# A change to a kernel

A Trainium2 kernel in Tile. Each change is traced through the code before it is run; then its result is given, and at the end why.

## The inputs

From the reference program:

~~~python
D_MODEL = 1024
BATCH = 1
SEQ = 256
DEPTH = 2
RET_HEADS = 4
RET_DK = 64
RET_DV = 128
RET_CHUNK = 128
ROPE_BASE = 10000.0
POOL_GROUPS = 4
POOL_DIM = 128
POOL_WINDOWS = (2, 4, 8, 16)
GDN_HEADS = 4
GDN_DK = 128
GDN_DV = 128
GDN_CONV = 4
GDN_CHUNK = 64
BRANCH_W = 512
N_BRANCH = 3
MOE_GROUPS = 4
MOE_EXPERTS_PER_GROUP = 4
MOE_TOP_K = 2
MOE_HIDDEN = 512
N_EXPERTS = MOE_GROUPS * MOE_EXPERTS_PER_GROUP
DEEPNORM_ALPHA = (2 * DEPTH) ** 0.25
DEEPNORM_BETA = (8 * DEPTH) ** -0.25
LN_EPS = 1e-5
RMS_EPS = 1e-6
IN_SIZES = (RET_HEADS * RET_DK, RET_HEADS * RET_DK, RET_HEADS * RET_DV, RET_HEADS * RET_DV,
            POOL_GROUPS * POOL_DIM,
            GDN_HEADS * GDN_DK, GDN_HEADS * GDN_DK, GDN_HEADS * GDN_DV, GDN_HEADS * GDN_DV,
            GDN_HEADS, GDN_HEADS,
            N_BRANCH * D_MODEL)
IN_COLS = sum(IN_SIZES)
kernel_name = "hybrid_retention_pool_gdn_hiermoe_deepnorm"
~~~

The reference program's inputs, by name, type and shape:

~~~text
x: float32 [1, 256, 1024]
w_in: float32 [2, 1024, 7176]
pool_w: float32 [2, 4, 128, 128]
pool_scale: float32 [2, 512]
conv_w: float32 [2, 4, 1536]
A_log: float32 [2, 4]
dt_bias: float32 [2, 4]
gdn_norm_w: float32 [2, 128]
w_branch: float32 [2, 3, 512, 1024]
w_out: float32 [2, 1024, 1024]
ln1_g: float32 [2, 1024]
ln1_b: float32 [2, 1024]
router_coarse_w: float32 [2, 1024, 4]
router_coarse_b: float32 [2, 4]
router_fine_w: float32 [2, 1024, 16]
router_fine_b: float32 [2, 16]
w_gate: float32 [2, 16, 1024, 512]
w_up: float32 [2, 16, 1024, 512]
w_down: float32 [2, 16, 512, 1024]
ln2_g: float32 [2, 1024]
ln2_b: float32 [2, 1024]
~~~

## The kernel

This version passes the check below. Parts that the changes do not touch are left out, as marked.

~~~python
import math
from contextlib import ExitStack
import numpy as np
import concourse.bass as bass
import concourse.tile as tile
from concourse import mybir
from concourse._compat import with_exitstack
F32 = mybir.dt.float32
F32R = mybir.dt.float32r
I32 = mybir.dt.int32
BF16 = mybir.dt.bfloat16
AF = mybir.ActivationFunctionType
ALU = mybir.AluOpType
AX = mybir.AxisListType
ET = mybir.EngineType
PSUM = bass.MemoryType.PSUM
P = 128
T = 256
D = 1024
# ... lines 20 to 24 left out
SLOTS = 32
NE = 16
BIG = 1e30
COL = {"rqk": 0, "rv": 512, "rg": 1024, "pu": 1536, "gq": 2048, "gk": 2560, "gv": 3072, "gz": 3584,
       "ba": 4096, "gate": 4104}
GROUPS = (0, 2, 1, 3)
# ... lines 31 to 45 left out
def make_consts():
# ... lines 47 to 63 left out
    for w in WINDOWS:
        cnt = np.minimum(t + 1, w)
# ... lines 66 to 84 left out
def trunk(ctx: ExitStack, tc: tile.TileContext, x, w_in, pool_w, pool_scale, conv_w, A_log, dt_bias, gdn_norm_w,
# ... lines 86 to 89 left out
    cpool = ctx.enter_context(tc.tile_pool(name="cpool", bufs=1))
# ... lines 91 to 93 left out
    pg_ = ctx.enter_context(tc.tile_pool(name="pg", bufs=1, space=PSUM))
    uid = [0]
    def mk(shape, tag, dt=F32, bufs=1, pool_=None):
        uid[0] += 1
        return (pool_ or pool).tile(shape, dt, tag=tag, name=f"{tag}_{uid[0]}", bufs=bufs)
    def ps_a():
        return mk([P, 512], "a", bufs=4, pool_=pa)
    turn = [0]
    def ps_t():
        turn[0] += 1
        if turn[0] > 0 and turn[0] % 4 == 0:
            return mk([P, 512], "g", bufs=1, pool_=pg_)
        return mk([P, 512], "t", bufs=3, pool_=pt)
    def ps4():
        return ps_t().rearrange("p (h i) -> p h i", h=4)
    def ps2():
        return ps_t().rearrange("p (h i) -> p h i", h=2)
    def page(tag, dt=F32, bufs=1, n=1024):
        return mk([P, n], tag, dt, bufs)
    def h4(t):
        return t.rearrange("p (h i) -> p h i", h=4)
# ... lines 115 to 117 left out
        if name in dbg:
            nc.gpsimd.dma_start(dbg[name], ap)
    def small(tag, shape, dt=F32, bufs=1):
        return mk(shape, "s_" + tag, dt, bufs)
    xt = cpool.tile([P, 2, D], F32, name="xt")
    cst = cpool.tile([P, DENSE_0], F32, name="cst")
    for b in range(2):
        nc.sync.dma_start(xt[:, b, :], x[0, b * P:(b + 1) * P, :])
        if b == 0:
# ... lines 127 to 132 stand in the diff
            return cst[:, o:o + w]
        if o < DENSE_1:
            return Mb[8][:, o - DENSE_0:o - DENSE_0 + w]
        return Mb[9][:, o - DENSE_1:o - DENSE_1 + w]
    ident, lt, maskd, tri, ones = C("ident"), C("lt"), C("maskd"), C("tri"), C("ones")
    sel8, selr, sel4 = C("sel8"), C("selr"), C("sel4")
    mlev = C("mlev").rearrange("p (l i) -> p l i", l=6)
    iota = C("iota")
    band0 = C("band")[:, 0:1024].rearrange("p (g t) -> p g t", g=4)
    band1 = C("band")[:, 1024:1536].rearrange("p (g t) -> p g t", g=4)
    decay = C("decay").rearrange("p (h t) -> p h t", h=4)
    cosb = C("cos").rearrange("p (b f) -> p b f", b=2)
    sinb = C("sin").rearrange("p (b f) -> p b f", b=2)
# ... lines 146 to 158 left out
    ring = list(R)
    def unit(src, cond=None):
        r = ring.pop(0)
        ring.append(r)
        view = r.rearrange("p (a b) -> p a b", a=src.shape[1])
        if cond is None:
            nc.sync.dma_start(view, src)
        else:
            nc.sync.dma_start(view, src, cond=cond)
        return view
    def rows(ap2):
        return ap2.rearrange("(p k) c -> p k c", p=P)
    def kp(ap2):
        return ap2.rearrange("(k p) c -> p k c", p=P)
    last_pow = [None]
# ... lines 174 to 177 left out
        last_pow[0] = nc.gpsimd.tensor_tensor(r, ve, C("mhalf")[:, 0:n], op=ALU.pow)
        return r
    def layer_norm(b, halves, g_bc, b_bc):
# ... lines 181 to 196 left out
        if b == 0:
            s = slice(512, 1024)
            nc.scalar.activation(xt[:, b, s], halves[1], AF.Identity, bias=nmr, scale=r)
            nc.gpsimd.tensor_mul(xt[:, b, s], xt[:, b, s], g_bc[:, s])
            nc.gpsimd.tensor_add(xt[:, b, s], xt[:, b, s], b_bc[:, s])
    def bcast(t, src, n):
        nc.gpsimd.dma_start(t[:, 0:n], src.to_broadcast([P, n]))
        return t[:, 0:n]
    def transpose_rows(src, b, evac):
        s = src.rearrange("p (c k) -> p k c", k=8)
        for q in range(2):
            p = ps4()
            for j in range(4):
                nc.tensor.transpose(p[:, j, :], s[:, 4 * q + j, :], ident)
            evac(p, slice(4 * q, 4 * q + 4), slice(b * P, (b + 1) * P))
    def split_evac(hi, lo):
        def f(p, ks, ts_):
            nc.scalar.copy(hi[:, ks, ts_], p)
# ... lines 215 to 222 stand in the diff
        return wh, wl
    def mm3(acc, hi, lo, wh, wl, first, last):
        nc.tensor.matmul(acc, hi, wh, start=first, stop=False)
        nc.tensor.matmul(acc, lo, wh, start=False, stop=False)
        nc.tensor.matmul(acc, hi, wl, start=False, stop=last)
    def mh(t):
        return t[:, None, :].to_broadcast([P, 4, P])
    def flat(v):
# ... lines 231 to 238 stand in the diff
            acc = [ps_a(), ps_a()]
            for hf in range(2):
                u = unit(rows(w_in[l])[:, 4 * hf:4 * hf + 4, c0:c0 + 512])
                for q in range(2):
                    wh, wl = split_w(flat(u[:, 2 * q:2 * q + 2, :]))
                    for kk in range(2):
                        k = 4 * hf + 2 * q + kk
                        s = slice(kk * 512, kk * 512 + 512)
                        for b in range(2):
                            mm3(acc[b], xh[:, k, tbs[b]], xl[:, k, tbs[b]], wh[:, s], wl[:, s], k == 0, k == 7)
# ... lines 249 to 255 stand in the diff
                load_prep()
            if ci == 2:
                nc.sync.dma_start(Mb[8][:, 0:DENSE_1 - DENSE_0], consts[:, DENSE_0:DENSE_1])
                nc.sync.dma_start(Mb[9][:, 0:CONST_W - DENSE_1], consts[:, DENSE_1:CONST_W])
            for hp in range(2):
                p = ps2()
                for hh in range(2):
                    h = 2 * hp + hh
                    for b in range(2):
                        nc.tensor.transpose(p[:, hh, tbs[b]], tok[:, b, h * P:(h + 1) * P], ident)
                for hh in range(2):
                    h = 2 * hp + hh
# ... lines 268 to 279 left out
        def sm(tag, shape=None):
# ... lines 281 to 320 left out
        for s, src in ((0, K), (1, Q)):
# ... lines 322 to 330 left out
        for hh in range(2):
# ... lines 332 to 341 left out
        brk, rqs = sm("brk"), sm("rqs")
# ... lines 343 to 350 left out
        pg = ps_t()[:, 0:8]
        nc.tensor.matmul(pg, lt, g.rearrange("p b h -> p (b h)"), start=True, stop=True)
        nc.vector.tensor_copy(gp.rearrange("p b h -> p (b h)"), pg)
        for b in range(2):
            gb = ps4()
# ... lines 356 to 408 left out
        for lev in range(1, 6):
            for b in range(2):
                ul = h4(page("ul", bufs=2, n=512))
# ... lines 412 to 415 left out
                zs = h4(page("zs", bufs=2, n=512))
# ... lines 417 to 440 left out
        for b in range(2):
            po = ps4()
            vn = h4(page("ul", bufs=2, n=512))
            for c in range(2):
# ... lines 445 to 466 left out
                else:
                    last = 64 * c + 63
                    for h in range(4):
                        nc.vector.scalar_tensor_tensor(Sst[:, h, :], Sst[:, h, :], E[:, b, h, last:last + 1],
                                                       p[:, h, :], op0=ALU.mult, op1=ALU.add)
            junk = page("t2", bufs=2, n=512)
            for h in range(4):
                nc.scalar.activation(GO[:, b, h, :], po[:, h, :], AF.Identity, scale=rqs[:, b, h:h + 1])
                nc.scalar.activation(junk[:, 0:P], GO[:, b, h, :], AF.Square, accum_out=oss[:, b, h:h + 1])
        nc.vector.tensor_scalar_mul(oss, oss, 1.0 / P)
        orr = rstd_of(oss.rearrange("p b h -> p (b h)"), 8, RMS_EPS, "orr")
        orr = orr.rearrange("p (b h) -> p b h", b=2)
        dump(f"gdn_o{l}", GO)
        mixed = [None, None]
        def new_y():
            return mk([P, 4, T], "yh", F32R), mk([P, 4, T], "yl", F32R)
        def lift(r, yh, yl):
# ... lines 484 to 490 stand in the diff
                    nc.scalar.activation(gates[b][:, half * 512:half * 512 + 512], acc[b], AF.Sigmoid)
            acc = [[ps_a(), ps_a()], [ps_a(), ps_a()]]
            us = [unit(kp(w_branch[l, r])[:, 2 * hf:2 * hf + 2, :]) for hf in range(2)]
            for half in range(2):
                s = slice(half * 512, half * 512 + 512)
                ws = [split_w(u[:, :, s], 512) for u in us]
                order = [(k, b) for k in range(2) for b in range(2)] + [(k, b) for b in range(2) for k in (2, 3)]
                for k, b in order:
                    wh, wl = ws[k // 2]
                    c = slice(k % 2 * 512, k % 2 * 512 + 512)
                    mm3(acc[b][half], yh[:, k, tbs[b]], yl[:, k, tbs[b]], wh[:, c], wl[:, c], k == 0, k == 3)
                for b in range(2):
                    if first:
                        nc.vector.tensor_tensor(mixed[b][:, s], acc[b][half], gates[b][:, s], op=ALU.mult)
                    else:
                        nc.vector.tensor_tensor(gates[b][:, s], acc[b][half], gates[b][:, s], op=ALU.mult)
                        (nc.gpsimd if r == 0 else nc.vector).tensor_add(mixed[b][:, s], mixed[b][:, s], gates[b][:, s])
        def transpose_y(src, b, yh, yl):
            p = ps4()
            for h in range(4):
                nc.tensor.transpose(p[:, h, :], src[:, h, :], ident)
# ... lines 512 to 518 stand in the diff
        rv = bh4(Mb[7][:, 0:1024])
        for b in range(2):
            nc.scalar.copy(rv[:, b], h4(acc[b]))
        rot = Mb[6][:, 0:1024].rearrange("p (b c) -> p b c", b=2)
        qkT = Mb[6][:, 1024:2048].rearrange("p (j t) -> p j t", j=4)
        for b in range(2):
            src = rtok[:, b, :].rearrange("p (h s f) -> p h s f", h=8, s=2)
            dst = rot[:, b, :].rearrange("p (h s f) -> p h s f", h=8, s=2)
            xc = page("t2", bufs=2, n=512).rearrange("p (h s f) -> p h s f", h=8, s=2)
            xs = page("t2", bufs=2, n=512).rearrange("p (h s f) -> p h s f", h=8, s=2)
            nc.gpsimd.tensor_mul(xc, src, cosb[:, b, None, None, :].to_broadcast([P, 8, 2, 32]))
            nc.gpsimd.tensor_mul(xs, src, sinb[:, b, None, None, :].to_broadcast([P, 8, 2, 32]))
            nc.vector.tensor_sub(dst[:, :, 0, :], xc[:, :, 0, :], xs[:, :, 1, :])
            nc.vector.tensor_add(dst[:, :, 1, :], xs[:, :, 0, :], xc[:, :, 1, :])
            p = ps4()
# ... lines 534 to 538 left out
        for hh in range(2):
# ... lines 540 to 549 left out
        for b in range(2):
# ... lines 551 to 555 left out
            nc.scalar.copy(ro[:, b], p)
# ... lines 557 to 559 left out
        rrs = rstd_of(rmv[:, :, 1], 8, LN_EPS, "rrs")
        acc = proj(COL["rg"])
        sg = bh4(Mb[6][:, 1024:2048])
        for b in range(2):
            nc.scalar.activation(sg[:, b], h4(acc[b]), AF.Silu)
        for b in range(2):
            for h in range(4):
                nc.vector.tensor_scalar(ro[:, b, h, :], ro[:, b, h, :], rmv[:, 4 * b + h, 0:1],
                                        rrs[:, 4 * b + h:4 * b + h + 1], op0=ALU.subtract, op1=ALU.mult)
# ... lines 569 to 575 stand in the diff
        nc.gpsimd.dma_start(pw, pool_w[l].rearrange("g c d -> c g d"))
        pT = sc0
        yh, yl = new_y()
        for q in range(2):
            p = ps2()
            for gg in range(2):
                gi = 2 * q + gg
                gs = slice(gi * P, (gi + 1) * P)
                nc.tensor.matmul(p[:, gg, 0:P], pu[:, 0, gs], band0[:, gi, 0:P], start=True, stop=True)
                nc.tensor.matmul(p[:, gg, P:T], pu[:, 0, gs], band0[:, gi, P:T], start=True, stop=False)
                nc.tensor.matmul(p[:, gg, P:T], pu[:, 1, gs], band1[:, gi, :], start=False, stop=True)
            nc.vector.tensor_copy(pT[:, 2 * q:2 * q + 2, :], p)
            p = ps2()
            for gg in range(2):
                gi = 2 * q + gg
                nc.tensor.matmul(p[:, gg, :], pw[:, gi, :], pT[:, gi, :], start=True, stop=True)
            for gg in range(2):
                gi = 2 * q + gg
# ... lines 594 to 598 left out
        yh, yl = new_y()
        for b in range(2):
            transpose_y(ro[:, b], b, yh, yl)
        lift(0, yh, yl)
        acc = proj(COL["gz"])
        nwb = bcast(sm("row", [P, P]), gdn_norm_w[l:l + 1, :], P)
        nwz = Dm
        for b in range(2):
            nc.scalar.activation(nwz[:, b], h4(acc[b]), AF.Silu)
            nc.gpsimd.tensor_mul(nwz[:, b], nwz[:, b], mh(nwb))
            for h in range(4):
                nc.vector.scalar_tensor_tensor(GO[:, b, h, :], GO[:, b, h, :], orr[:, b, h:h + 1], nwz[:, b, h, :],
                                               op0=ALU.mult, op1=ALU.mult)
        yh, yl = new_y()
        for b in range(2):
            transpose_y(GO[:, b], b, yh, yl)
# ... lines 615 to 626 stand in the diff
            ws = [split_w(u[:, kk, :]) for kk in range(2)]
            order = [(kk, b) for kk in range(2) for b in range(2)] if u4 < 3 else [(kk, b) for b in range(2) for kk in range(2)]
            for kk, b in order:
                k = 2 * u4 + kk
                wh, wl = ws[kk]
                for half in range(2):
                    s = slice(half * 512, half * 512 + 512)
                    mm3(acc[b][half], mxh[:, k, tbs[b]], mxl[:, k, tbs[b]], wh[:, s], wl[:, s], k == 0, k == 7)
        for b in range(2):
            for half in range(2):
                s = slice(half * 512, half * 512 + 512)
                nc.vector.scalar_tensor_tensor(xt[:, b, s], xt[:, b, s], ALPHA, acc[b][half], op0=ALU.mult, op1=ALU.add)
            layer_norm(b, [xt[:, b, 0:512], xt[:, b, 512:1024]], lng, lnb)
        dump(f"x1_{l}", xt)
        wr = small("wsm", [P, 8, 32])
        nc.vector.memset(wr, 0.0)
        nc.gpsimd.dma_start(wr[:, :, 0:4], rows(rc_w[l]))
        nc.gpsimd.dma_start(wr[:, :, 4:20], rows(rf_w[l]))
        rbn, rb = small("rbn", [P, 20]), small("rb", [P, 20])
        nc.gpsimd.dma_start(rbn[:, 0:4], rc_b[l:l + 1, :].to_broadcast([P, 4]))
        nc.gpsimd.dma_start(rbn[:, 4:20], rf_b[l:l + 1, :].to_broadcast([P, 16]))
# ... lines 648 to 654 stand in the diff
            transpose_rows(xt[:, b, :], b, ev32)
        p = ps_t()
        for i in range(2):
            for j in range(4):
                k = 4 * i + j
                nc.tensor.matmul(p[32 * j:32 * j + 32, 0:T], wr[:, k, :], xT[:, k, :],
                                 start=i == 0, stop=i == 1, tile_position=(0, 32 * j))
        part = page("zs", bufs=2, n=512)
        nc.vector.tensor_copy(part[:, 0:T], p[:, 0:T])
        plg = ps_t()[:, 0:40].rearrange("p (b c) -> p b c", b=2)
        for b in range(2):
            routed = nc.tensor.matmul(plg[:, b, :], part[:, tbs[b]], selr, start=True, stop=True)
        lg = small("lg", [P, 2, 20])
        nc.vector.tensor_tensor(lg, plg, rb[:, None, :].to_broadcast([P, 2, 20]), op=ALU.add)
        acc = [[ps_a(), ps_a()], [ps_a(), ps_a()]]
        aid = small("row", [P, P])
        nc.gpsimd.tensor_scalar_mul(aid, ident, ALPHA)
        def start_acc(b, after):
            with tc.issue_after(after.ins):
# ... lines 674 to 685 stand in the diff
        other = lg5[:, :, None, :].to_broadcast([P, 10, 4, 4])
        own = lg5[:, :, :, None].to_broadcast([P, 10, 4, 4])
        ge, gt = (page("ul", bufs=2, n=160).rearrange("p (b x) -> p b x", b=2) for _ in range(2))
        beat = small("beat", [P, 2, 5, 4])
        nc.vector.tensor_tensor(ge.rearrange("p b (g e o) -> p (b g) e o", g=5, e=4), other, own, op=ALU.is_ge)
        nc.vector.tensor_tensor(gt.rearrange("p b (g e o) -> p (b g) e o", g=5, e=4), other, own, op=ALU.is_gt)
        nc.vector.tensor_tensor(ge, ge, C("before")[:, None, :].to_broadcast([P, 2, 80]), op=ALU.mult)
        nc.vector.tensor_tensor(ge, ge, gt, op=ALU.max)
        nc.vector.tensor_reduce(beat.rearrange("p b g e -> p (b g e)"),
                                ge.rearrange("p b (x o) -> p (b x) o", o=4), axis=AX.X, op=ALU.add)
        ohg = small("ohg", [P, 2, 4])
        nc.vector.tensor_scalar(ohg, beat[:, :, 0, :], 0.0, None, op0=ALU.is_equal)
        fine = beat[:, :, 1:5, :]
        og = ohg[:, :, :, None].to_broadcast([P, 2, 4, 4])
        sel = small("sel", [P, 2, 4, 4], BF16)
        for b in range(2):
            nc.vector.scalar_tensor_tensor(sel[:, b].rearrange("p e g -> p g e"), fine[:, b], 1.5, og[:, b],
                                           op0=ALU.is_lt, op1=ALU.mult)
        sel = sel.rearrange("p b e g -> p (b e g)")
        pp = ps_t()[:, 0:48]
        nc.tensor.matmul(pp[:, 0:32], trib, sel, start=True, stop=False)
# ... lines 707 to 734 stand in the diff
        e2, w1 = small("e2", [P, 2]), small("w1", [P, 2])
        for b in range(2):
            nc.vector.scalar_tensor_tensor(oh1[:, b], fine[:, b], 0.0, og[:, b], op0=ALU.is_equal, op1=ALU.mult)
            nc.vector.scalar_tensor_tensor(oh2[:, b], fine[:, b], 1.0, og[:, b], op0=ALU.is_equal, op1=ALU.mult)
        nc.vector.tensor_reduce(mx, lg[:, :, 0:4], axis=AX.X, op=ALU.max)
        nc.vector.tensor_sub(dif, oh2, oh1)
        nc.vector.tensor_sub(ce, lg[:, :, 0:4], b4(mx))
        nc.vector.tensor_mul(dif, dif, lg[:, :, 4:20].rearrange("p b (g e) -> p b g e", g=4))
        nc.scalar.activation(ce, ce, AF.Exp)
        nc.vector.tensor_reduce(e2, dif.rearrange("p b g e -> p b (g e)"), axis=AX.X, op=ALU.add)
        nc.vector.tensor_reduce(pg, ce, axis=AX.X, op=ALU.add)
        nc.scalar.activation(e2, e2, AF.Exp)
        nc.vector.reciprocal(pg, pg)
        nc.vector.tensor_scalar_add(w1, e2, 1.0)
        nc.vector.reciprocal(w1, w1)
        nc.vector.tensor_mul(w1, w1, pg)
        nc.vector.tensor_mul(e2, e2, w1)
        comb = small("comb", [P, 2, 4, 4])
        for b in range(2):
            nc.vector.tensor_scalar_mul(oh1[:, b], oh1[:, b], w1[:, b:b + 1])
        for b in range(2):
            nc.vector.scalar_tensor_tensor(comb[:, b].rearrange("p e g -> p g e"), oh2[:, b], e2[:, b:b + 1], oh1[:, b],
# ... lines 757 to 951 stand in the diff
    for b in range(2):
        nc.sync.dma_start(out[0, b * P:(b + 1) * P, :], xt[:, b, :])
_INS = ["x", "w_in", "pool_w", "pool_scale", "conv_w", "A_log", "dt_bias", "gdn_norm_w", "w_branch", "w_out",
        "ln1_g", "ln1_b", "router_coarse_w", "router_coarse_b", "router_fine_w", "router_fine_b",
        "w_gate", "w_up", "w_down", "ln2_g", "ln2_b"]
_OUTS = [((1, T, D), "float32")]
def kernel(**inputs):
    import concourse.bacc as _bacc
    from concourse.bass_utils import run_bass_kernel_spmd as _run
# ... lines 961 to 963 left out
    for name in _INS + ["consts"]:
        a = np.ascontiguousarray(inputs[name])
        arrays[f"in_{name}_dram"] = a
        args.append(nc.dram_tensor(f"in_{name}_dram", a.shape, mybir.dt.from_np(a.dtype), kind="ExternalInput").ap())
    for i, (shape, dtype) in enumerate(_OUTS):
        dt = mybir.dt.from_np(np.dtype(dtype))
        args.append(nc.dram_tensor(f"out_{i}_dram", shape, dt, kind="ExternalOutput").ap())
# ... lines 971 to 974 left out
~~~

## The check

Each version is built for the chip and then run in the instruction-level simulator with its race detector on. The run must end, and the outputs must be finite and agree with the reference within bounds. A version can fail by a data race, a semaphore race, a deadlock, NaN or inf, wrong values, a read of memory that it has not written, or a refusal by the build. The simulator fills memory that was never written with NaN and refuses most reads of bytes that still belong to an earlier tile. Tile gives a tile its slot at its first write; tiles of one tag take their slots in the order in which the code first writes them, while other ready work may be reordered; a deadlock over slots is found when the kernel is built.

## Change 1, to the kernel above

~~~diff
--- before.py
+++ after.py
@@ -127,6 +127,16 @@
             nc.sync.dma_start(cst[:, 0:FIRST_W], consts[:, 0:FIRST_W])
     R = [mk([P, 2048], f"R{i}") for i in range(5)]
     Mb = [mk([P, 2048], f"M{i}") for i in range(10)]
+    X1, X2, T16, W0, W1 = (mk([P, 2048], n) for n in ("X1", "X2", "T16", "W0", "W1"))
+    W2 = mk([P, 1024], "W2")
+    whs = [W0[:, 0:1024], W0[:, 1024:2048], W2]
+    wls = [W1[:, 0:1024], W1[:, 1024:2048]]
+    toks = [T16[:, 0:1024], T16[:, 1024:2048]]
+    def nxt(slots, dt=F32):
+        slots.append(slots.pop(0))
+        return slots[-1] if dt is F32 else slots[-1].bitcast(dt)
+    def rr_(t):
+        return t.rearrange("p (k t) -> p k t", k=8).bitcast(F32R)
     def C(name):
         o, w = CONST[name]
         if o < DENSE_0:
@@ -215,8 +225,8 @@
             nc.vector.tensor_sub(lo[:, ks, ts_], p, hi[:, ks, ts_])
         return f
     def split_w(src, n=None):
-        wh = mk([P, 1024], "wh", F32R, 3)
-        wl = mk([P, 1024], "wl", F32R, 2)
+        wh = nxt(whs, F32R)
+        wl = nxt(wls, F32R)
         h, lo = (wh, wl) if n is None else (w.rearrange("p (k n) -> p k n", n=n) for w in (wh, wl))
         nc.scalar.copy(h, src)
         nc.vector.tensor_sub(lo, src, h)
@@ -231,8 +241,7 @@
         return v.rearrange("p a b -> p (a b)")
     tbs = [slice(0, P), slice(P, T)]
     for l in range(DEPTH):
-        xh = mk([P, 8, T], "xh", F32R)
-        xl = mk([P, 8, T], "xl", F32R)
+        xh, xl = rr_(X1), rr_(X2)
         for b in range(2):
             transpose_rows(xt[:, b, :], b, split_evac(xh, xl))
         def proj(c0):
@@ -249,7 +258,7 @@
             return acc
         def gdn_conv(which, ci, cv):
             acc = proj(COL[which])
-            tok = page("tok", bufs=2).rearrange("p (b c) -> p b c", b=2)
+            tok = nxt(toks).rearrange("p (b c) -> p b c", b=2)
             for b in range(2):
                 nc.scalar.copy(tok[:, b, :], acc[b])
             if l == 0 and ci == 1:
@@ -484,7 +493,7 @@
             first = mixed[0] is None
             if first:
                 mixed[:] = [page(f"mix{b}") for b in range(2)]
-            gates = [page("tok", bufs=2) for b in range(2)]
+            gates = [nxt(toks) for b in range(2)]
             for half in range(2):
                 acc = proj(COL["gate"] + r * 1024 + half * 512)
                 for b in range(2):
@@ -512,7 +521,7 @@
             nc.scalar.copy(yh[:, :, tbs[b]], p)
             nc.vector.tensor_sub(yl[:, :, tbs[b]], p, yh[:, :, tbs[b]])
         acc = proj(COL["rqk"])
-        rtok = page("tok", bufs=2).rearrange("p (b c) -> p b c", b=2)
+        rtok = nxt(toks).rearrange("p (b c) -> p b c", b=2)
         for b in range(2):
             nc.scalar.copy(rtok[:, b, :], acc[b])
         acc = proj(COL["rv"])
@@ -569,7 +578,7 @@
             nc.gpsimd.tensor_mul(ro[:, b], ro[:, b], sg[:, b])
         dump(f"ret{l}", ro)
         acc = proj(COL["pu"])
-        pu = page("tok", bufs=2).rearrange("p (b c) -> p b c", b=2)
+        pu = nxt(toks).rearrange("p (b c) -> p b c", b=2)
         for b in range(2):
             nc.scalar.copy(pu[:, b, :], acc[b])
         pw = h4(page("t2", bufs=2, n=512))
@@ -615,12 +624,11 @@
         lift(2, yh, yl)
         for b in range(2):
             dump(f"mixed{l}_{b}", mixed[b])
-        mxh = mk([P, 8, T], "xh", F32R)
-        mxl = mk([P, 8, T], "xl", F32R)
+        mxh, mxl = rr_(X1), rr_(X2)
         for b in range(2):
             transpose_rows(mixed[b], b, split_evac(mxh, mxl))
-        lng = bcast(page("tok", bufs=2), ln1_g[l:l + 1, :], D)
-        lnb = bcast(page("tok", bufs=2), ln1_b[l:l + 1, :], D)
+        lng = bcast(nxt(toks), ln1_g[l:l + 1, :], D)
+        lnb = bcast(nxt(toks), ln1_b[l:l + 1, :], D)
         acc = [[ps_a(), ps_a()], [ps_a(), ps_a()]]
         for u4 in range(4):
             u = unit(rows(w_out[l])[:, 2 * u4:2 * u4 + 2, :])
@@ -648,7 +656,7 @@
         for at, g in enumerate(GROUPS):
             nc.gpsimd.tensor_copy(rb[:, at:at + 1], rbn[:, g:g + 1])
             nc.gpsimd.tensor_copy(rb[:, 4 + 4 * at:8 + 4 * at], rbn[:, 4 + 4 * g:8 + 4 * g])
-        xT = mk([P, 8, T], "xh")
+        xT = X1.rearrange("p (k t) -> p k t", k=8)
         def ev32(p, ks, ts_):
             nc.scalar.copy(xT[:, ks, ts_], p)
         for b in range(2):
@@ -674,12 +682,6 @@
                 for half in range(2):
                     nc.tensor.matmul(acc[b][half], aid, xt[:, b, half * 512:half * 512 + 512], start=True, stop=False)
         start_acc(0, routed)
-        xth = [mk([P, D], "wh", F32R, 3) for b in range(2)]
-        xtl = [mk([P, D], "wl", F32R, 2) for b in range(2)]
-        for b in range(2):
-            nc.scalar.copy(xth[b], xt[:, b, :])
-            with tc.issue_after(last_pow[0].ins):
-                nc.gpsimd.tensor_sub(xtl[b], xt[:, b, :], xth[b])
         def b4(t):
             return t[:, :, None].to_broadcast([P, 2, 4])
         lg5 = lg.rearrange("p b (g e) -> p (b g) e", g=5)
@@ -707,28 +709,35 @@
         nc.tensor.matmul(pp[:, 16:32], onesb, sel[:, 0:16], start=False, stop=True)
         nc.tensor.matmul(pp[:, 32:48], onesb, sel[:, 0:16], start=True, stop=False)
         counted = nc.tensor.matmul(pp[:, 32:48], onesb, sel[:, 16:32], start=False, stop=True)
-        start_acc(1, counted)
         pos = small("pos", [P, 2, 16])
         nc.vector.scalar_tensor_tensor(pos.rearrange("p b e -> p (b e)"), pp[:, 0:32], 1.0, sel, op0=ALU.add, op1=ALU.mult)
-        G = mk([P, 2, NE, SLOTS], "wh", F32R, 3)
-        for b in range(2):
-            nc.vector.tensor_tensor(G[:, b], pos[:, b, :, None].to_broadcast([P, NE, SLOTS]),
-                                    iota[:, None, 0:SLOTS].to_broadcast([P, NE, SLOTS]), op=ALU.is_equal)
+        def quad_slots(q):
+            G = mk([P, 2, 4, SLOTS], "t2", F32, 2)
+            for b in range(2):
+                nc.vector.tensor_tensor(G[:, b], pos[:, b, 4 * q:4 * q + 4, None].to_broadcast([P, 4, SLOTS]),
+                                        iota[:, None, 0:SLOTS].to_broadcast([P, 4, SLOTS]), op=ALU.is_equal)
+            return [G[:, b].rearrange("p e s -> p (e s)") for b in range(2)]
+        xks = [xt[:, b, :].rearrange("p (c k) -> p k c", k=8) for b in range(2)]
+        xgs = [X1[:, 1024 * i:1024 * i + 1024].rearrange("p (k s) -> p k s", k=8) for i in range(2)]
+        def gather(dst, picks, ks, turns):
+            p = ps_t()
+            width = dst.shape[2]
+            view = p[:, 0:len(ks) * width].rearrange("p (k s) -> p k s", s=width)
+            for i, k in enumerate(ks):
+                for b in range(2):
+                    done = nc.tensor.matmul(view[:, i, :], xks[b][:, k, :], picks[b], start=b == 0, stop=b == 1)
+            if turns % 2:
+                nc.vector.tensor_copy(dst[:, ks[0]:ks[-1] + 1, :], view)
+            else:
+                nc.scalar.copy(dst[:, ks[0]:ks[-1] + 1, :], view)
+            return done
+        Gq = quad_slots(0)
         cnt = small("cnt", [P, 16], I32)
         nc.vector.tensor_copy(cnt, pp[:, 32:48])
-        turn[0] += 1
-        xg = [mk([P, 4, NE * SLOTS], "xl"), mk([P, 4, NE * SLOTS], "xh")]
-        for k in range(8):
-            p = ps_t()
-            for b in range(2):
-                for i, xx in enumerate((xth[b], xtl[b])):
-                    nc.tensor.matmul(p, xx.rearrange("p (c k) -> p k c", k=8)[:, k, :],
-                                     G[:, b].rearrange("p e s -> p (e s)"), start=b + i == 0, stop=b + i == 2)
-            if k % 2:
-                nc.scalar.copy(xg[k // 4][:, k % 4, :], p)
-            else:
-                nc.vector.tensor_copy(xg[k // 4][:, k % 4, :], p)
-        scratch = page("t2", bufs=2, n=128)
+        for i in range(4):
+            done = gather(xgs[0], Gq, [2 * i, 2 * i + 1], i)
+        start_acc(1, done)
+        scratch = page("zs", bufs=2, n=512)[:, 0:128]
         oh1, oh2, dif = (scratch[:, 32 * i:32 * i + 32].rearrange("p (b g e) -> p b g e", b=2, g=4)
                          for i in range(3))
         mx, ce, pg = small("mx", [P, 2]), small("ce", [P, 2, 4]), small("pg", [P, 2])
@@ -757,195 +766,214 @@
                                            op0=ALU.mult, op1=ALU.add)
         comb = comb.rearrange("p b e g -> p b (e g)")
         dump(f"comb{l}", comb)
-        def scatter(gT, ys, halves=(0, 1), last=False):
+        spv = nc.values_load_multi_w_load_instructions(cnt[0:1, :], engines=[ET.SP], min_val=0, max_val=T)[1]
+        dense_ring = list(ring)
+        ring[:] = [Mb[i] for i in (0, 1, 2, 3, 4, 8, 7, 9, 6, 5)] + ring + [W0, W1, X2, T16]
+        held = len(ring)
+        units = []
+        def expert_unit(i):
+            e, j = divmod(i, 6)
+            we_ = GROUPS[e % 4] * 4 + e // 4
+            if j < 4:
+                src = rows((w_up if j % 2 else w_gate)[l, we_])[:, 4 * (j // 2):4 * (j // 2) + 4, :]
+            else:
+                src = kp(w_down[l, we_])[:, 2 * (j - 4):2 * (j - 4) + 2, :]
+            units.append(unit(src, spv[e] > 0 if i >= held else None))
+        def fetch(upto):
+            while len(units) < min(upto, 6 * NE):
+                expert_unit(len(units))
+        hhs = [page("ul", bufs=2, n=512) for _ in range(2)]
+        y = page("mix0")
+        for t in hhs:
+            nc.gpsimd.memset(t, 0.0)
+        nc.gpsimd.memset(y, 0.0)
+        gu = mk([P, 512], "g", bufs=1, pool_=pg_)
+        turn[0] = -100000
+        def weigh(hi, lo, src, w):
+            nc.scalar.activation(hi, src, AF.Identity, scale=w)
+            nc.vector.scalar_tensor_tensor(lo, src, w, hi, op0=ALU.mult, op1=ALU.subtract)
+        def picks(e, base, rep, n):
+            gg = small("wsm", [P, 2, rep, n])
             for b in range(2):
-                for half in halves:
-                    for i, yy in enumerate(ys):
-                        nc.tensor.matmul(acc[b][half], gT[:, tbs[b]], yy[:, half * 512:half * 512 + 512], start=False,
-                                         stop=last and i == 1)
-        gwT = mk([P, 4, T], "tok", F32R, 2)
-        wq = small("wq", [P, 4])
-        flat_G = [G[:, b].rearrange("p e s -> p (e s)").bitcast(F32) for b in range(2)]
-        def slot_rows(after):
-            with tc.issue_after(after.ins):
-                for q in range(4):
-                    p = ps_t()
-                    for b in range(2):
-                        nc.tensor.transpose(p[:, tbs[b]], flat_G[b][:, q * P:(q + 1) * P], ident)
-                    nc.scalar.copy(gwT[:, q, :], p[:, 0:T])
-        def slot_weights(after):
-            p = ps_t()[:, 0:16].rearrange("p (q e) -> p q e", q=4)
-            with tc.issue_after(after.ins):
-                for q in range(4):
-                    for b in range(2):
-                        nc.tensor.matmul(p[:, q, :], flat_G[b][:, q * P:(q + 1) * P], comb[:, b, 4 * q:4 * q + 4],
-                                         start=b == 0, stop=b == 1)
-            w4 = scratch[:, 96:112].rearrange("p (q e) -> p q e", q=4)
-            nc.vector.tensor_tensor(w4, p, C("quad")[:, None, :].to_broadcast([P, 4, 4]), op=ALU.mult)
-            nc.vector.tensor_reduce(wq, w4, axis=AX.X, op=ALU.add)
-        def picks(e, base, tag):
-            gg = page(tag, bufs=2, n=256).rearrange("p (b s) -> p b s", b=2)
-            for b in range(2):
-                nc.vector.tensor_scalar(gg[:, b, :], iota, float(base), pos[:, b, e:e + 1], op0=ALU.add, op1=ALU.is_equal)
-            return gg
-        def widen(gg, wg, wu, ho, split):
-            if split:
-                xo = [mk([P, 8, P], "yh", F32R), mk([P, 8, P], "yl", F32R)]
-            else:
-                xo = [mk([P, 8, P], "yh")]
-            for q in range(2):
-                p = ps4()
-                for j in range(4):
-                    for b in range(2):
-                        nc.tensor.matmul(p[:, j, :], xt[:, b, :].rearrange("p (c k) -> p k c", k=8)[:, 4 * q + j, :],
-                                         gg[:, b, :], start=b == 0, stop=b == 1)
-                nc.scalar.copy(xo[0][:, 4 * q:4 * q + 4, :], p)
-                if split:
-                    nc.vector.tensor_sub(xo[1][:, 4 * q:4 * q + 4, :], p, xo[0][:, 4 * q:4 * q + 4, :])
-            pr = ps_t(), ps_t()
-            for p, w in zip(pr, (wg, wu)):
-                for hf in range(2):
-                    for q in range(2):
-                        if split:
-                            wh, wl = split_w(flat(w[hf][:, 2 * q:2 * q + 2, :]))
-                        for kk in range(2):
-                            k = 4 * hf + 2 * q + kk
-                            s = slice(kk * 512, kk * 512 + 512)
-                            if split:
-                                mm3(p, xo[0][:, k, :], xo[1][:, k, :], wh[:, s], wl[:, s], k == 0, k == 7)
-                            else:
-                                nc.tensor.matmul(p, xo[0][:, k, :], w[hf][:, 2 * q + kk, :], start=k == 0, stop=k == 7)
-            nc.scalar.activation(ho, pr[0], AF.Silu)
-            nc.vector.tensor_mul(ho, ho, pr[1])
-        def narrow(e, gg, wd, ho, split):
-            goT = mk([P, T], "s_wsm", F32R)
+                nc.vector.tensor_scalar(gg[:, b], iota[:, None, 0:n].to_broadcast([P, rep, n]), float(base),
+                                        pos[:, b, e:e + 1], op0=ALU.add, op1=ALU.is_equal)
+            return [gg[:, b, 0, :] for b in range(2)], [gg[:, b].rearrange("p r s -> p (r s)") for b in range(2)]
+        def slot_turn(e, gg, goT):
             wo = small("wo", [P, 1])
             p = ps_t()
             for b in range(2):
-                nc.tensor.transpose(p[:, tbs[b]], gg[:, b, :], ident)
+                nc.tensor.transpose(p[:, tbs[b]], gg[b], ident)
             for b in range(2):
-                nc.tensor.matmul(p[:, T:T + 1], gg[:, b, :], comb[:, b, e:e + 1], start=b == 0, stop=b == 1)
-            nc.scalar.copy(goT, p[:, 0:T])
-            nc.scalar.copy(wo, p[:, T:T + 1])
+                nc.tensor.matmul(p[:, T:T + 1], gg[b], comb[:, b, e:e + 1], start=b == 0, stop=b == 1)
+            nc.vector.tensor_copy(goT, p[:, 0:T])
+            nc.vector.tensor_copy(wo, p[:, T:T + 1])
+            return wo
+        def overflow_64(e, base):
+            u = units[6 * e:6 * e + 6]
+            gg, twice = picks(e, base, 2, 64)
+            buf = page("yh")
+            xo = buf[:, 0:512].rearrange("p (k s) -> p k s", k=8)
+            hoT = buf[:, 512:768].rearrange("p (k s) -> p k s", k=4)
+            goT = buf[:, 768:1024].bitcast(F32R)
+            for i in range(2):
+                gather(xo, gg, list(range(4 * i, 4 * i + 4)), i)
+            p = ps_t()
+            for k in range(8):
+                for j in range(2):
+                    nc.tensor.matmul(p[64 * j:64 * j + 64, :], xo[:, k, :], u[j + 2 * (k // 4)][:, k % 4, :],
+                                     start=k == 0, stop=k == 7, tile_position=(0, 64 * j))
+            ho = page("yl", n=512)
+            nc.scalar.activation(ho[64:128, :], p[0:64, :], AF.Silu)
+            nc.vector.tensor_mul(ho[64:128, :], ho[64:128, :], p[64:128, :])
+            wo = slot_turn(e, twice, goT)
+            p = ps_t()
+            for k in range(4):
+                nc.tensor.transpose(p[:, 64 * k:64 * k + 64], ho[64:128, k * P:(k + 1) * P], ident[64:128, 64:128])
+            nc.scalar.copy(hoT, p[:, 0:T].rearrange("p (k s) -> p k s", k=4))
+            p = ps_t()
+            for k in range(4):
+                for j in range(2):
+                    nc.tensor.matmul(p[64 * j:64 * j + 64, :], hoT[:, k, :], u[4 + k // 2][:, k % 2, 512 * j:512 * j + 512],
+                                     start=k == 0, stop=k == 3, tile_position=(0, 64 * j))
+            yo = mk([P, 2, 512], "mix1", F32R)
+            weigh(yo[:, 0, :], yo[:, 1, :], p, wo)
+            for i in range(2):
+                for b in range(2):
+                    for j in range(2):
+                        r = slice(64 * j, 64 * j + 64)
+                        nc.tensor.matmul(acc[b][j], goT[r, tbs[b]], yo[r, i, :], start=False, stop=False)
+        def overflow_128(e, base):
+            u = units[6 * e:6 * e + 6]
+            gg, once = picks(e, base, 1, P)
+            xo = page("yh").rearrange("p (k s) -> p k s", k=8)
+            for i in range(2):
+                gather(xo, gg, list(range(4 * i, 4 * i + 4)), i)
+            pr = ps_t(), ps_t()
+            for j, p in enumerate(pr):
+                for k in range(8):
+                    nc.tensor.matmul(p, xo[:, k, :], u[j + 2 * (k // 4)][:, k % 4, :], start=k == 0, stop=k == 7)
+            ho = page("yl", n=512)
+            nc.scalar.activation(ho, pr[0], AF.Silu)
+            nc.vector.tensor_mul(ho, ho, pr[1])
+            goT = mk([P, T], "yh", F32R)
+            wo = slot_turn(e, once, goT)
             p = ps4()
             for k in range(4):
                 nc.tensor.transpose(p[:, k, :], ho[:, k * P:(k + 1) * P], ident)
-            if split:
-                hoT = [mk([P, 4, P], "zs", F32R, 2), mk([P, 4, P], "ul", F32R, 2)]
-                nc.scalar.copy(hoT[0], p)
-                nc.vector.tensor_sub(hoT[1], p, hoT[0])
-            else:
-                hoT = [h4(page("zs", bufs=2, n=512))]
-                nc.scalar.copy(hoT[0], p)
-            yo = mk([P, D], "yh", F32R), mk([P, D], "yl", F32R)
-            py = ps_t(), ps_t()
-            for k in range(4):
-                wk = wd[k // 2][:, k % 2, :]
-                if split:
-                    wh, wl = split_w(wk)
-                for half in range(2):
-                    s = slice(half * 512, half * 512 + 512)
-                    if split:
-                        mm3(py[half], hoT[0][:, k, :], hoT[1][:, k, :], wh[:, s], wl[:, s], k == 0, k == 3)
-                    else:
-                        nc.tensor.matmul(py[half], hoT[0][:, k, :], wk[:, s], start=k == 0, stop=k == 3)
+            hoT = h4(page("zs", bufs=2, n=512))
+            nc.scalar.copy(hoT, p)
+            hi, lo = mk([P, D], "mix1", F32R), mk([P, D], "yl", F32R)
             for half in range(2):
                 s = slice(half * 512, half * 512 + 512)
-                weigh(yo, py[half], wo, s)
-                scatter(goT, yo, (half,))
-        def weigh(ys, src, w, s):
-            nc.scalar.activation(ys[0][:, s], src, AF.Identity, scale=w)
-            nc.vector.scalar_tensor_tensor(ys[1][:, s], src, w, ys[0][:, s], op0=ALU.mult, op1=ALU.subtract)
-        ring[:] = [Mb[i] for i in (0, 1, 2, 3, 4, 8, 7, 9, 6, 5)] + ring
-        spv = nc.values_load_multi_w_load_instructions(cnt[0:1, :], engines=[ET.SP], min_val=0, max_val=T)[1]
-        def fetch(e):
-            we_ = GROUPS[e % 4] * 4 + e // 4
-            srcs = []
-            for i in range(2):
-                srcs += [rows(w_gate[l, we_])[:, 4 * i:4 * i + 4, :], rows(w_up[l, we_])[:, 4 * i:4 * i + 4, :]]
-            for i in range(2):
-                srcs.append(kp(w_down[l, we_])[:, 2 * i:2 * i + 2, :])
-            us = [unit(src, spv[e] > 0 if 6 * e + i >= len(ring) else None) for i, src in enumerate(srcs)]
-            return us[0:4:2], us[1:4:2], us[4:6]
-        def gate_up(e, half, w, p):
-            es = slice(e * SLOTS, (e + 1) * SLOTS)
-            for k in range(4 * half, 4 * half + 4):
+                p = ps_t()
+                for k in range(4):
+                    nc.tensor.matmul(p, hoT[:, k, :], u[4 + k // 2][:, k % 2, s], start=k == 0, stop=k == 3)
+                weigh(hi[:, s], lo[:, s], p, wo)
+                for yy in (hi, lo):
+                    for b in range(2):
+                        nc.tensor.matmul(acc[b][half], goT[:, tbs[b]], yy[:, s], start=False, stop=False)
+        def gate_up(e):
+            xg = xgs[e // 4 % 2]
+            es = slice(e % 4 * SLOTS, (e % 4 + 1) * SLOTS)
+            p, hh = gu, hhs[e % 2]
+            for k in range(8):
                 for j in range(4):
                     c = (j % 2) * 256
-                    done = nc.tensor.matmul(p[32 * j:32 * j + 32, 0:256], xg[k // 4][:, k % 4, es],
-                                     w[j // 2][half][:, k % 4, c:c + 256], start=k == 0, stop=k == 7,
+                    nc.tensor.matmul(p[32 * j:32 * j + 32, 0:256], xg[:, k, es],
+                                     units[6 * e + j // 2 + 2 * (k // 4)][:, k % 4, c:c + 256], start=k == 0, stop=k == 7,
                                      tile_position=(0, 32 * j))
-            return done
-        def scatter_quad(q, last=False):
-            ys = mk([P, D], "mix1", F32R), mk([P, D], "yl", F32R)
-            for half in range(2):
-                s = slice(half * 512, half * 512 + 512)
-                weigh(ys, y[:, s], wq[:, q:q + 1], s)
-                scatter(gwT[:, q, :], ys, (half,), last)
-        w = fetch(0)
-        gu = mk([P, 512], "g", bufs=1, pool_=pg_).rearrange("p (i c) -> p i c", i=2)
-        turn[0] = -1000
-        p = gu[:, 0]
-        gate_up(0, 0, w, p)
-        for e in range(NE):
-            done = gate_up(e, 1, w, p)
-            if e % 4 == 0:
-                if e:
-                    scatter_quad(e // 4 - 1)
-                y = page("mix0")
-            hh = page("ul", bufs=2, n=512)
             nc.scalar.activation(hh[64:128, 0:256], p[0:64, 0:256], AF.Silu)
             nc.vector.tensor_mul(hh[64:128, 256:512], hh[64:128, 0:256], p[64:128, 0:256])
-            if e == 0:
-                slot_rows(done)
-                slot_weights(done)
-            with tc.issue_after(done.ins):
-                n = nc.values_load(cnt[0:1, e:e + 1], engines=[ET.PE, ET.DVE, ET.Activation], min_val=0, max_val=T,
-                                   skip_runtime_bounds_check_because="a count of tokens, at most T")
-            gg = picks(e, SLOTS, "t2")
-            ho, ho_more = page("mix1", n=512), page("ul", bufs=2, n=512)
-            with tc.If(n > SLOTS):
-                with tc.If(n > SLOTS + P):
-                    widen(picks(e, SLOTS + P, "zs"), w[0], w[1], ho_more, False)
-                widen(gg, w[0], w[1], ho, True)
-            if e + 1 < NE:
-                w_next = fetch(e + 1)
-                p_next = gu[:, (e + 1) % 2]
-                gate_up(e + 1, 0, w_next, p_next)
+        def turned(e):
+            hh = hhs[e % 2]
             p = ps_t()[:, 0:128].rearrange("p (c s) -> p c s", c=2)
             for c in range(2):
                 nc.tensor.transpose(p[:, c, :], hh[64:128, 256 + c * P:256 + (c + 1) * P], ident[64:128, 64:128])
             hT = small("hT", [P, 2, 2, SLOTS])
             nc.vector.tensor_copy(hT, p.rearrange("p c (f s) -> p f c s", f=2))
+            return hT
+        def down(e, hT):
             p = ps_t()
             for k in range(4):
                 for j in range(4):
                     nc.tensor.matmul(p[32 * j:32 * j + 32, 0:256], hT[:, k // 2, k % 2, :],
-                                     w[2][k // 2][:, k % 2, 256 * j:256 * j + 256], start=k == 0, stop=k == 3,
+                                     units[6 * e + 4 + k // 2][:, k % 2, 256 * j:256 * j + 256], start=k == 0, stop=k == 3,
                                      tile_position=(0, 32 * j))
             ys = slice(32 * (e % 4), 32 * (e % 4) + 32)
-            if e % 4 < 3:
-                y4 = page("zs", bufs=2, n=256)
-                nc.scalar.copy(y4, p[:, 0:256])
             for j in range(4):
-                dst, rs = y[ys, 256 * j:256 * j + 256], slice(32 * j, 32 * j + 32)
-                if e % 4 < 3:
-                    nc.gpsimd.tensor_copy(dst, y4[rs, :])
-                elif j % 2:
-                    nc.vector.tensor_copy(dst, p[rs, 0:256])
+                dst, src = y[ys, 256 * j:256 * j + 256], p[32 * j:32 * j + 32, 0:256]
+                if j % 2:
+                    nc.vector.tensor_copy(dst, src)
                 else:
-                    nc.scalar.copy(dst, p[rs, 0:256])
-            with tc.If(n > SLOTS):
-                with tc.If(n > SLOTS + P):
-                    narrow(e, picks(e, SLOTS + P, "zs"), w[2], ho_more, False)
-                narrow(e, gg, w[2], ho, True)
-            if e + 1 < NE:
-                w, p = w_next, p_next
-        scatter_quad(NE // 4 - 1, True)
+                    nc.scalar.copy(dst, src)
+        def slot_rows(G, q):
+            p = ps_t()
+            for b in range(2):
+                nc.tensor.transpose(p[:, tbs[b]], G[b], ident)
+            for b in range(2):
+                nc.tensor.matmul(p[:, T:T + 4], G[b], comb[:, b, 4 * q:4 * q + 4], start=b == 0, stop=b == 1)
+            gT = mk([P, 512], "zs", F32R, 2)[:, 0:T]
+            nc.scalar.copy(gT, p[:, 0:T])
+            wq, w4 = small(("mx", "pg")[q % 2], [P, 1]), small("ce", [P, 4])
+            nc.vector.tensor_tensor(w4, p[:, T:T + 4], C("quad"), op=ALU.mult)
+            nc.vector.tensor_reduce(wq, w4, axis=AX.X, op=ALU.add)
+            return gT, wq
+        def scatter(gT, wq, last=False):
+            hi, lo = mk([P, D], "mix1", F32R), mk([P, D], "yl", F32R)
+            for half in range(2):
+                s = slice(half * 512, half * 512 + 512)
+                weigh(hi[:, s], lo[:, s], y[:, s], wq)
+                for i, yy in enumerate((hi, lo)):
+                    for b in range(2):
+                        nc.tensor.matmul(acc[b][half], gT[:, tbs[b]], yy[:, s], start=False, stop=last and i == 1)
+        fetch(held)
+        ahead = small("brk", [P, 1])
+        nc.scalar.activation(ahead, comb[:, 0, 0:1], AF.Silu)
+        ns = {}
+        rowsq = {}
+        Gs = {0: Gq}
+        for e in range(NE):
+            q = e // 4
+            ns[e] = nc.values_load(cnt[0:1, e:e + 1], engines=[ET.PE, ET.DVE, ET.Activation], min_val=0, max_val=T,
+                                   skip_runtime_bounds_check_because="a count of tokens, at most T")
+            with tc.If(ns[e] > 0):
+                with tc.If(ns[e] > SLOTS) as more:
+                    with tc.If(ns[e] > SLOTS + 64) as most:
+                        overflow_128(e, SLOTS)
+                        gate_up(e)
+                        with tc.If(ns[e] > SLOTS + P):
+                            overflow_128(e, SLOTS + P)
+                    with most.Else():
+                        overflow_64(e, SLOTS)
+                        gate_up(e)
+                with more.Else():
+                    gate_up(e)
+            if e:
+                hT = turned(e - 1)
+            if e % 4 == 1 and q < 3:
+                Gs[q + 1] = quad_slots(q + 1)
+            if q < 3:
+                ks = ([], [0, 1], [2, 3, 4], [5, 6, 7])[e % 4]
+                if ks:
+                    gather(xgs[(q + 1) % 2], Gs[q + 1], ks, e)
+            if e % 4 == 2:
+                rowsq[q] = slot_rows(Gs[q], q)
+            if e % 4 == 1 and q:
+                scatter(*rowsq[q - 1])
+            if e:
+                with tc.If(ns[e - 1] > 0):
+                    down(e - 1, hT)
+            fetch(6 * e + 4 + held)
+        hT = turned(NE - 1)
+        with tc.If(ns[NE - 1] > 0):
+            down(NE - 1, hT)
+        scatter(*rowsq[3], True)
         turn[0] = 0
+        gb = ring[0]
         ring[:] = [r for r in ring if any(r is x_ for x_ in R)]
-        lng = bcast(page("tok", bufs=2), ln2_g[l:l + 1, :], D)
-        lnb = bcast(page("yh"), ln2_b[l:l + 1, :], D)
+        lng, lnb = gb[:, 0:1024], gb[:, 1024:2048]
+        nc.sync.dma_start(lng, ln2_g[l:l + 1, :].to_broadcast([P, D]))
+        nc.sync.dma_start(lnb, ln2_b[l:l + 1, :].to_broadcast([P, D]))
         for b in range(2):
             layer_norm(b, acc[b], lng, lnb)
         dump(f"x2_{l}", xt)
~~~

### Trace

1. Hunks in order.
- New fixed tiles X1, X2, T16, W0, W1 (2048 fp32 each) and W2 (1024), with rotators `whs`, `wls`, `toks`.
- `split_w`, `xh/xl`, `tok`, `gates`, `rtok`, `pu`, `mxh/mxl`, `lng/lnb` and `xT` move onto them.
- `xth/xtl` go. `G` becomes a per-quad tile on tag t2. `gather` fills `xgs`, the two halves of X1. `start_acc(1, ...)` moves later, and `scratch` moves to zs.
- The expert loop is rewritten: a 19-buffer ring, persistent `hhs`, `y` and `gu`, `overflow_64/128`, `turned`, `down`, `slot_rows`, `scatter`. The ln2 rows go to `ring[0]`.

2. Space. Removed: xh 8, xl 8, tok 2x4, wh 3x4, wl 2x4 = 44 KiB. Added: five of 8 plus 4 = 44 KiB. New t2 and zs uses (at most 512 fp32) fit the existing slots, and yh/yl/mix uses stay within 1024. `s_wsm` takes 2*2*64 = 256 fp32, as `wr` did. PSUM is 4 "a" + 3 "t" + 1 "g" = 8 banks.

3. Fixed tiles lose slot release. Is a rotated reuse ordered? Each `nxt` returns a region of a tracked tile, so read-before-overwrite is derived from the accesses. `ws = [split_w(...) for u in us]` holds two wh and two wl, with 3 and 2 places: no live overwrite. `ws` in the w_out loop also holds two. `gates` takes both halves of T16, and `proj` does not take from toks. `lng/lnb` take both halves. The gdn `tok` values are transposed before the second next call.

4. F32R operands. `xh` is X1 bitcast, written by `nc.scalar.copy(hi[:, ks, ts_], p)` and read as F32R; `wh`, `wl`, `goT`, `yo` are likewise written through an F32R view. The same bytes hold fp32 at other times (`xT`, expert units), but an F32R write precedes each F32R read. Whether a builder check looks at the whole tile rather than the bytes is not visible, and the Trainium skill does not say.

5. Ring. It holds 10 + 5 + 4 = 19 entries. `fetch(held)` issues units 0..18 unconditionally, unit 18 into T16. T16's previous contents (`lnb`, `lng`) are read by the ln1 norm, earlier in code. Is any unit overwritten early? After trip e, `fetch(6 * e + 4 + held)` reaches unit 6e+22, which replaces unit 6e+3. Trip 0: replaces 0..3, read by `gate_up(0)`. Trip 7: up to unit 64 replacing 45, the last gate/up unit of expert 7. `down(7)` needs 46, 47, still held. Trip 15 is capped at 96. Overflow of e reads units 6e+4 and 6e+5 inside trip e. No premature overwrite.

6. Conditional loads. Unit i >= 19 loads on `spv[e] > 0`; its readers sit under `tc.If(ns[e] > 0)` or the same test in `down`. Both come from `cnt`, so a skipped load is never read.

7. Unwritten bytes when an expert is empty. `turned` reads `hh[64:128, 256:512]` always, and `gpsimd.memset(t, 0.0)` covers it. `scatter` reads all `y`, also memset. Stale `y` rows of an empty expert meet zero rows of `gT` and zero `wq`, because no `pos` equals those slots; a finite number times zero. Closed.

8. `y` order. `scatter(*rowsq[q - 1])` at e = 4q+1 precedes `down(4q)` in that trip and follows `down(4q-1)` at e = 4q. For q = 1: e=4 writes row block 3, e=5 scatters, then `down(4)` writes block 0. Last: `down(15)`, then `scatter(*rowsq[3], True)`. `hhs[e % 2]` is turned in trip e+1 and rewritten in e+2.

9. `xgs`. Quad 0 comes from four gathers of two k. For q=0, trips 1, 2, 3 fill `xgs[1]` with k 0-1, 2-4, 5-7: all 8, 384 columns at most. `xgs[0]` is refilled in trips 5-7, after its last use at e=3. X1 is read as `xT` by the router before any gather.

10. Slots. t2: `Gs[0]` lives to trip 2, `Gs[1]` is first written in trip 1 and read to 6, `Gs[2]` in trip 5: at most two alive. zs: one `gT` from 4q+2 to 4q+5, plus `hoT` inside an If. "mx" and "pg" alternate: q=0 ends at trip 5, q=2 begins at 10. `overflow_128` takes yh twice, but `xo`'s last read (the `pr` matmuls) precedes `goT`'s write; `lo` on yl follows the transposes of `ho`. mix1 is released before each next use. In t, at most three banks are needed: `pr` and one more. No cyclic wait.

11. Does ps_t touch "g" while `gu` lives? `turn[0] = -100000` fails `turn[0] > 0`. It is set to 0 after the loop.

12. Is `overflow_64` right? Column tiles (0,64j) write disjoint quadrants; gate is `u[0], u[2]` and up is `u[1], u[3]`. Each start clears only its own two quadrants, by the Trainium skill's PSUM page. Output rows 64j+s hold columns 512j; `twice` repeats the slots so `goT` and `wo` match both halves. The final matmuls contract rows 64j..64j+63 into `acc[b][j]`.

13. Row tiles. The PSUM page warns that different row tiles must not write one bank at once. Here j=0 writes only `acc[b][0]` and j=1 only `acc[b][1]`, separate banks. Later full-height scatters use every row group, so they overlap those rows and are not a disjoint row tile running beside them. The warning does not apply.

14. Ranges: 33..96 by 64; 33..160 then 161..288 by 128. T=256 is covered. In both branches `gate_up(e)` runs once.

15. Accumulation. `start_acc(1, done)` starts `acc[1]` before the first overflow or scatter on the in-order PE, and `acc[0]` earlier still. Stop falls on the last i=1 matmul per bank. `slot_rows` does its transposes first, then a two-step group at columns 256..259 that finishes before another start.

16. Engines inside Ifs: only PE, DVE and Activation, the three that load n. `most.Else` and `more.Else` directly follow their Ifs. No DMA or Pool operand is in PSUM. `down` moves one quadrant to another from PSUM on ACT and DVE, each in distinct rows; Tile serializes same-bank access.

17. Constants. Late reads include `ident`, `iota` and `C("quad")`, while Mb[8] and Mb[9] now get units before `quad` is read. `C` places names by offset; CONST is left out. The old code read `quad` after `fetch(0)` had taken Mb[8] (ring place 5), so it is not there; Mb[9] was still intact then, so the old code does not exclude it. Its use as a small routing table suggests `cst`, but the printed lines do not prove it.

18. End. 96 mod 19 = 1, so `ring[0]` is Mb[1], unit 77 (expert 12, read by `down(12)`). The two ln2 DMAs follow that read under tracking. The filter by `R` restores five entries.

19. Weighing: no fault was found. The riskiest new access is the reuse of 19 buffers by unit, closed by `fetch(6 * e + 4 + held)`. What remains open is the place of `quad` and a possible F32R producer check. The forecast is a pass.

Verdict before the run: it passes the check (chance of passing: 77 in 100).

### Result

The version deadlocked.

~~~text
DeadlockException: Deadlock detected!
Tile s_row_1287_11127 (needed by I-11128, InstTensorScalarPtr from kernel.py::679) is waiting for a slot of tag 's_row' of pool 'pool' (bufs=1); all of that tag's slots are held by s_row_1242_10660.
Tile t2_752_6465 (needed by I-6466, InstTensorTensor from kernel.py::717) is waiting for a slot of tag 't2' of pool 'pool' (bufs=2); all of that tag's slots are held by t2_366_3243, t2_558_4847.
Tile zs_431_3758 (needed by I-3696, BassTileConditionalBlock from kernel.py::939) is waiting for a slot of tag 'zs' of pool 'pool' (bufs=2); only 1 of that tag's slots is held (by zs_416_3657), but this control-flow block can't start until as many are free as its body uses.
If the tiles on a line above must be live at the same time, raise bufs= for their tag or give some of them another tag.
  line 999, in kernel: with tile.TileContext(nc) as tc:
~~~

## Trying a fix

The zs line is the root. Its block I-3696 is the outer `tc.If(ns[e] > 0)` of trip 3 in layer 0: counting `mk` calls back from `zs_431`, its first `hoT`, gives `zs_416` as `gT` from `slot_rows(Gs[0], 0)` in trip 2. The body has `hoT` in two `overflow_128` calls and so asks for both zs slots, while `gT` holds one until `scatter` in trip 5, behind that block. Step 10 counted one plus one. The t2 line follows: `t2_366` and `t2_558` are `Gs[1]` and `Gs[2]`, and `Gs[3]`, `t2_752`, waits because trip 6 never reads `Gs[1]`. The `s_row` line is layer 1's `aid`, likely behind `nwb`. The change's `gT = mk([P, 512], "zs", F32R, 2)[:, 0:T]` sets this off. `gT` needs bytes no block body allocates; W2 is idle here and costs no space.

~~~diff
--- before.py
+++ after.py
@@ -913,5 +913,5 @@
             for b in range(2):
                 nc.tensor.matmul(p[:, T:T + 4], G[b], comb[:, b, 4 * q:4 * q + 4], start=b == 0, stop=b == 1)
-            gT = mk([P, 512], "zs", F32R, 2)[:, 0:T]
+            gT = W2[:, T * (q % 2):T * (q % 2) + T].bitcast(F32R)
             nc.scalar.copy(gT, p[:, 0:T])
             wq, w4 = small(("mx", "pg")[q % 2], [P, 1]), small("ce", [P, 4])
~~~

Both zs slots are free at every block. W2 is outside the ring, and `split_w` does not run in the loop. Its two 256-column regions alternate by quad, and each is read before its rewrite. Other tags held across trips, such as t2, ul, mix0, mx and pg, are not allocated in the bodies. Space is unchanged. A hidden fault may remain: `C("quad")` may lie in Mb[9], which a unit overwrites before trip 2. That and unprinted lines keep the chance moderate. Chance of passing: 77 in 100.

The patched version was refused by the build.

~~~text
DOES NOT COMPILE: [INTERNAL_ERROR] [NCC_INLA001] Unhandled exception with message: === BIR verification failed ===
Reason: Instruction output is consumed by FP32r matmult I-132 but is not rounded to FP32r
Instruction: I-2510
Opcode: DMACopy
Instruction Source: (DMACopy: I-2510)Source Kernel "kernel:"File "kernel.py",line 175
Output index: 0
Argument AP:
Access Pattern: [[2048,128],[1,2048]]
Offset: 0
Memory Location: {W0_19_93}@SB<0,175680>(128x8192)#Internal DebugInfo: <W0_19_93||[128, 2048]>
[cut]
~~~

### A second try, on top of the first

The run got past scheduling, so the zs fault is gone and a second one shows: the refusal that step 4 left open. The message, cut after its first frames, names DMACopy I-2510 writing all 2048 columns of `W0_19`, and FP32r matmul I-132 as the consumer. Both `split_w` halves and an expert unit use this one tile. The DMA comes later, so writing F32R before each F32R read does not satisfy this check. `W1` and `X2` mix `split_w` or `xl` data with units; `X1` mixes `xh` with `xT` and `xgs`; `buf` in `overflow_64` mixes `xo`, `hoT` and `goT`. The repair must separate the tiles by type. F32R and fp32 tiles on one tag still share its slot and add no space. `W2` becomes F32R, `T16` stays fp32, and `goT` takes a zs tile.

~~~diff
--- before.py
+++ after.py
@@ -128,14 +128,10 @@
     R = [mk([P, 2048], f"R{i}") for i in range(5)]
     Mb = [mk([P, 2048], f"M{i}") for i in range(10)]
-    X1, X2, T16, W0, W1 = (mk([P, 2048], n) for n in ("X1", "X2", "T16", "W0", "W1"))
-    W2 = mk([P, 1024], "W2")
-    whs = [W0[:, 0:1024], W0[:, 1024:2048], W2]
-    wls = [W1[:, 0:1024], W1[:, 1024:2048]]
+    T16 = mk([P, 2048], "T16")
+    W2 = mk([P, 1024], "W2", F32R)
     toks = [T16[:, 0:1024], T16[:, 1024:2048]]
-    def nxt(slots, dt=F32):
+    def nxt(slots):
         slots.append(slots.pop(0))
-        return slots[-1] if dt is F32 else slots[-1].bitcast(dt)
-    def rr_(t):
-        return t.rearrange("p (k t) -> p k t", k=8).bitcast(F32R)
+        return slots[-1]
     def C(name):
         o, w = CONST[name]
@@ -226,6 +222,6 @@
         return f
     def split_w(src, n=None):
-        wh = nxt(whs, F32R)
-        wl = nxt(wls, F32R)
+        wh = nxt(whs)
+        wl = nxt(wls)
         h, lo = (wh, wl) if n is None else (w.rearrange("p (k n) -> p k n", n=n) for w in (wh, wl))
         nc.scalar.copy(h, src)
@@ -242,5 +238,8 @@
     tbs = [slice(0, P), slice(P, T)]
     for l in range(DEPTH):
-        xh, xl = rr_(X1), rr_(X2)
+        W0, W1 = mk([P, 2048], "W0", F32R), mk([P, 2048], "W1", F32R)
+        whs = [W0[:, 0:1024], W0[:, 1024:2048], W2]
+        wls = [W1[:, 0:1024], W1[:, 1024:2048]]
+        xh, xl = mk([P, 8, T], "X1", F32R), mk([P, 8, T], "X2", F32R)
         for b in range(2):
             transpose_rows(xt[:, b, :], b, split_evac(xh, xl))
@@ -625,5 +624,5 @@
         for b in range(2):
             dump(f"mixed{l}_{b}", mixed[b])
-        mxh, mxl = rr_(X1), rr_(X2)
+        mxh, mxl = mk([P, 8, T], "X1", F32R), mk([P, 8, T], "X2", F32R)
         for b in range(2):
             transpose_rows(mixed[b], b, split_evac(mxh, mxl))
@@ -657,4 +656,5 @@
             nc.gpsimd.tensor_copy(rb[:, at:at + 1], rbn[:, g:g + 1])
             nc.gpsimd.tensor_copy(rb[:, 4 + 4 * at:8 + 4 * at], rbn[:, 4 + 4 * g:8 + 4 * g])
+        X1 = mk([P, 2048], "X1")
         xT = X1.rearrange("p (k t) -> p k t", k=8)
         def ev32(p, ks, ts_):
@@ -769,5 +769,6 @@
         spv = nc.values_load_multi_w_load_instructions(cnt[0:1, :], engines=[ET.SP], min_val=0, max_val=T)[1]
         dense_ring = list(ring)
-        ring[:] = [Mb[i] for i in (0, 1, 2, 3, 4, 8, 7, 9, 6, 5)] + ring + [W0, W1, X2, T16]
+        spare = [mk([P, 2048], n) for n in ("W0", "W1", "X2")]
+        ring[:] = [Mb[i] for i in (0, 1, 2, 3, 4, 8, 7, 9, 6, 5)] + ring + spare + [T16]
         held = len(ring)
         units = []
@@ -815,5 +816,5 @@
             xo = buf[:, 0:512].rearrange("p (k s) -> p k s", k=8)
             hoT = buf[:, 512:768].rearrange("p (k s) -> p k s", k=4)
-            goT = buf[:, 768:1024].bitcast(F32R)
+            goT = mk([P, T], "zs", F32R, 2)
             for i in range(2):
                 gather(xo, gg, list(range(4 * i, 4 * i + 4)), i)
@@ -913,5 +914,5 @@
             for b in range(2):
                 nc.tensor.matmul(p[:, T:T + 4], G[b], comb[:, b, 4 * q:4 * q + 4], start=b == 0, stop=b == 1)
-            gT = W2[:, T * (q % 2):T * (q % 2) + T].bitcast(F32R)
+            gT = W2[:, T * (q % 2):T * (q % 2) + T]
             nc.scalar.copy(gT, p[:, 0:T])
             wq, w4 = small(("mx", "pg")[q % 2], [P, 1]), small("ce", [P, 4])
~~~

No printed tile is then both read by an FP32r matmul and written as fp32. The tag sizes are unchanged. Each fp32 tile is first written after the F32R tile's last read, and `fetch(held)` fills the three spare buffers unconditionally. `goT` adds a zs tile to the `overflow_64` branch, and both slots are free when the block starts. The risks are the slot count over both branches, and values: the place of `quad` is still unproven. Chance of passing: 77 in 100.

The patched version passed the check.

The run confirms that both faults are cured for the check; the patched version was not run on a chip. `gT` now lies outside every rotating tag, and the typed tiles are separate. It gives up the change's fixed `X1`, `X2`, `W0` and `W1`, so slot release orders their phases again. In the printed code each FP32r read already followed an F32R write of its bytes, so the split by type satisfies the build's check and does not change what those matmuls read. The `goT` and `W2` type hunks were not tested alone, so their need is unproven. The printed code shows no further place to mend.

## Why change 1 failed

The rule comes from the first message: a control-flow block whose tiles hold none of a tag's slots yet starts only when as many of them are free as its whole body uses. Before the change `gwT`, on tag tok, held the slot rows, so no `zs` tile lived across a block.

The refusal gives the second rule: a write such as this DMACopy of a kernel input, into a tile that an FP32r matmul consumes, must round to FP32r, even where, as here, the plain write comes after that matmul. Separate tiles of one tag meet it.

On a chip. The build stops while the instructions are being ordered, so no program exists and nothing reaches a chip.

The trace in hindsight. Step 10 had the lifetime of `gT` right, and it spans the blocks of trips 3, 4 and 5. It then counted a single `hoT`, as though tiles in the block took slots one at a time, and wrote "No cyclic wait". The block is scheduled as a discrete unit. Adding one held slot to two wanted, against `bufs=2`, shows the shortage. The held slot cannot be freed first, because `scatter` in trip 5 reads `y`, which `down(3)` fills from what the block of trip 3 computes.

In the earlier kernel the `zs` tile `y4` was copied out before its trip's second If, so it did not have to outlive a block either.

Step 4 named the second fault and left it open, since the check's scope was not visible. Its argument about the order of writes and reads was not enough for the build. Step 19 carried both steps into the forecast. The doubt of step 17 about `quad` did not show as a failure in any run.

To carry over. When a tile from a rotating tag that the body does not use is kept alive across a Tile `If`, add the slots it holds to those that the whole body of the block uses, nested blocks included, and compare with `bufs`. Count the body's tiles of that tag, but at most `bufs`: the patched body has more than two `zs` tiles, and it passes with two slots. Then check whether the tile's last reader depends on that block. When tiles are merged to save space, also keep F32R data that matmuls read and plain fp32 data in separate tiles; they can share a tag.
